# A change to a kernel

A Trainium2 kernel in raw Bass. Each change is traced through the code before it is run; then its result is given, and at the end why.

## The inputs

From the reference program:

~~~python
D_MODEL = 1024
BATCH = 1
SEQ = 2048
DEPTH = 1
CHUNK = 64
N_MIXERS = 3
EPS = 1e-6
GLA_HEADS = 4
GLA_DK = D_MODEL // (2 * GLA_HEADS)
GLA_DV = D_MODEL // GLA_HEADS
GLA_RANK = 16
GLA_TAU = 16.0
SSD_DINNER = 2 * D_MODEL
SSD_HEADDIM = 64
SSD_HEADS = SSD_DINNER // SSD_HEADDIM
SSD_GROUPS = 8
SSD_HPG = SSD_HEADS // SSD_GROUPS
SSD_DSTATE = 128
SSD_CONV = 4
S5_GROUP = 16
S5_GROUPS = D_MODEL // S5_GROUP
S5_STATE = 64
FFN_HIDDEN = ((-(-8 * D_MODEL // 3)) + 255) // 256 * 256
kernel_name = 'chunk_causal_hybrid_gla_ssd_s5'
~~~

The reference program's inputs, by name, type and shape:

~~~text
x: float32 [1, 2048, 1024]
norm_mix_g: float32 [1, 1024]
norm_ffn_g: float32 [1, 1024]
gla_w_in: float32 [1, 1024, 3088]
gla_w_a2: float32 [1, 16, 512]
gla_b_a: float32 [1, 512]
gla_norm_g: float32 [1, 1024]
gla_w_out: float32 [1, 1024, 1024]
ssd_w_in: float32 [0, 1024, 6176]
ssd_conv_w: float32 [0, 4, 4096]
ssd_conv_b: float32 [0, 4096]
ssd_dt_bias: float32 [0, 32]
ssd_a_log: float32 [0, 32]
ssd_d: float32 [0, 32]
ssd_norm_g: float32 [0, 2048]
ssd_w_out: float32 [0, 2048, 1024]
s5_log_dt: float32 [0, 64]
s5_a_re: float32 [0, 64, 64]
s5_a_im: float32 [0, 64, 64]
s5_b_re: float32 [0, 64, 64, 16]
s5_b_im: float32 [0, 64, 64, 16]
s5_c_re: float32 [0, 64, 16, 64]
s5_c_im: float32 [0, 64, 16, 64]
s5_d: float32 [0, 1024]
s5_w_glu: float32 [0, 1024, 2048]
ffn_w_gu: float32 [1, 1024, 5632]
ffn_w_down: float32 [1, 2816, 1024]
final_norm_g: float32 [1024]
~~~

## The kernel

This version passes the check below. Parts that the changes do not touch are left out, as marked.

~~~python
from contextlib import ExitStack
import concourse.bass as bass
from concourse import mybir
P = 128
F32 = mybir.dt.float32
F32R = mybir.dt.float32r
I32 = mybir.dt.int32
BF16 = mybir.dt.bfloat16
ALU = mybir.AluOpType
ACT = mybir.ActivationFunctionType
CHUNK = 64
EPS = 1e-6
# ... lines 13 to 15 left out
def gla_layer(nc, x, norm_mix_g, norm_ffn_g, w_in, w_a2, b_a, gla_norm_g, w_out, w_gu, w_down, final_norm_g, out):
    _, SEQ, D = x.shape
    RANK, QK = w_a2.shape[1], w_a2.shape[2]
# ... lines 19 to 23 left out
    T = 512
    NB = SEQ // T
    NT = T // P
    KD = D // P
    KV = VD // P
    HALF = D // 2
    UNIT = 512
    NP = HID // (2 * P)
    NS = SEQ // (2 * T)
# ... lines 33 to 43 left out
    with ExitStack() as ctx:
# ... lines 45 to 50 left out
        def sb(name, offset, shape, dt=F32):
            return nc.alloc_sbuf_tensor_at(name, shape, dt, offset=offset)
# ... lines 53 to 63 left out
        XS = region(16384)
        HH = region(16384)
        RING = region(24576)
        OT = region(32768)
        OG = region(4096)
        JUNK = region(2048)
        GFFN = region(4096)
# ... lines 71 to 87 left out
        assert end <= XS
        qf, qb, kf, kb = (qk_scaled[:, n, :] for n in range(4))
        softlog = qk_scaled
        xs = sb("xs", XS, [P, NT, D])
        h = sb("h", HH, [P, NT, D])
        ring_hi = sb("ring_hi", RING, [P, 4, UNIT], F32R)
        ring_lo = sb("ring_lo", RING + 8192, [P, 4, UNIT], F32R)
        raw = sb("raw", RING + 16384, [P, 2, 2, UNIT])
        oT_lo = sb("oT_lo", OT, [P, KV, T], F32R)
        oT_hi = sb("oT_hi", OT + 16384, [P, KV, T], F32R)
# ... lines 98 to 106 stand in the diff
        x_op = [sb(f"x_op{i}", xop_at[i], [P, 4, 2, T], F32R) for i in range(7)]
        w_raw = [sb(f"w_raw{n}", MIX + 90112 + 8192 * n, [P, 2048]) for n in range(2)]
        w_t2 = sb("w_t2", MIX + 81920, [P, UNIT])
        w_t3 = sb("w_t3", MIX + 81920 + 2048, [P, UNIT])
        op_at = [MIX + 86016, RING + 16384, RING + 20480, RING, RING + 4096, RING + 8192, RING + 12288]
        w_op = [sb(f"w_op{i}", op_at[i], [P, 2, UNIT], F32R) for i in range(7)]
        x1 = sb("x1", MIX + 106496, [P, T])
        u2 = sb("u2", MIX + 106496 + 2048, [P, T])
        u3 = sb("u3", JUNK, [P, T])
        x1b, u2b, u3b = (sb(f"{n}b", start, [P, T]) for n, start in (("x1", OG), ("u2", OG + 2048), ("u3", GFFN)))
        ct = sb("ct", OT, [P, T])
# ... lines 118 to 123 left out
        w_t2b = sb("w_t2b", GFFN, [P, UNIT])
        w_t3b = sb("w_t3b", GFFN + 2048, [P, UNIT])
        p1_sum = [sb(f"p1_sum{n}", start, [P, HALF])
                  for n, start in enumerate((MIX + 106496, MIX + 106496 + 2048, OT, JUNK))]
        junk_d = sb("junk_d", OT + 2048, [P, HALF], BF16)
        g_fin = sb("g_fin", OT + 4096, [P, D])
        acc = [[[sb(f"acc0_{th}{j}", (XS, HH)[th] + 4096 * j, [P, D]) for j in range(4)] for th in range(2)]]
        ht = [[sb(f"ht{n}", OT + 8192 + 4096 * n, [P, D]) for n in range(2)], [acc[0][th][1] for th in range(2)]]
        acc.append([[sb(f"acc1_{th}{j}", OT + 16384 + 4096 * (2 * j + th), [P, D]) for j in range(2)] +
                    [ht[0][th], acc[0][th][0]] for th in range(2)])
# ... lines 134 to 139 stand in the diff
        def sems(name, n):
            return [sem(f"{name}{i}") for i in range(n)]
        mix_loaded, wa_loaded, wa2_loaded, b_loaded, norms_loaded = (
            sem(n) for n in ("mix_loaded", "wa_loaded", "wa2_loaded", "b_loaded", "norms_loaded"))
        masks, wa_ready, pool_init, dve_init = (sem(n) for n in ("masks", "wa_ready", "pool_init", "dve_init"))
        h_loaded = sems("h_loaded", NT)
        x_loaded, h_stored = sem("x_loaded"), sem("h_stored")
        raw_loaded = sems("raw_loaded", 2)
        unit_hi, unit_split, unit_used = sem("unit_hi"), sems("unit_split", 4), sems("unit_used", 4)
        squared, variance_done, root_guess, newton_done, rstd_ready = (
            sem(n) for n in ("squared", "variance_done", "root_guess", "newton_done", "rstd_ready"))
        xs_ready, xs_turned, xT_hi_done, xT_lo_done, xf_done = (
            sem(n) for n in ("xs_ready", "xs_turned", "xT_hi_done", "xT_lo_done", "xf_done"))
        a_done, aT_hi_done, aT_done, z_done, z_abs, z_min, z_exp, z_log, z_sub, z_scan = (
            sem(n) for n in ("a_done", "aT_hi_done", "aT_done", "z_done", "z_abs", "z_min", "z_exp", "z_log", "z_sub",
                             "z_scan"))
        odd_kept, lend_done, ends_done, lc_ready, decays = (
            sem(n) for n in ("odd_kept", "lend_done", "ends_done", "lc_ready", "decays"))
        k_scaled, vr_done, v_hi_done, v_done, r_silu, r_done = (
            sem(n) for n in ("k_scaled", "vr_done", "v_hi_done", "v_done", "r_silu", "r_done"))
        kt_done, k_hi_done, k_tok_done, past_done, future_done, past_copied, scores_ready, scores_hi_done, scores_split \
            = (sem(n) for n in ("kt_done", "k_hi_done", "k_tok_done", "past_done", "future_done", "past_copied",
                                "scores_ready", "scores_hi_done", "scores_split"))
        ds_done, state_in_done, state_done, o_done, og_done, oT_done, oT_hi_done, oT_lo_done = (
            sem(n) for n in ("ds_done", "state_in_done", "state_done", "o_done", "og_done", "oT_done", "oT_hi_done",
                             "oT_lo_done"))
# ... lines 166 to 171 stand in the diff
        op_hi, op_ready, prod = sems("op_hi", 7), sems("op_ready", 7), sems("prod", 7)
        p1_kept, u2_done, u3_done, c22_done, c21_done, c12_done, c11_done, d21_done = (
            sem(n) for n in ("p1_kept", "u2_done", "u3_done", "c22_done", "c21_done", "c12_done", "c11_done",
                             "d21_done"))
        silu_done, hid_made, hid_hi, hid_lo = (sem(n) for n in ("silu_done", "hid_made", "hid_hi", "hid_lo"))
        stage_stored = sems("stage_stored", 4)
        hid_loaded = sems("hid_loaded", 7)
        fin_loaded, fin_added, fin_scaled, fin_summed = (
            sem(n) for n in ("fin_loaded", "fin_added", "fin_scaled", "fin_summed"))
        ht_loaded, out_stored = sems("ht_loaded", 2), sems("out_stored", 4)
        tail_weighed, tail_scaled = sem("tail_weighed"), sem("tail_scaled")
# ... lines 183 to 201 left out
        U_QUADS = 4 * NP
        BANK = (0, 1, 2, 1, 0, 1, 2)
# ... lines 204 to 209 left out
        slices, slice_of = [], {}
        for B in range(NS):
            for part, (p0, pairs) in enumerate(SLICES):
                quads = [U_QUADS + B * NP + p0 + j for j in range(pairs)]
# ... lines 214 to 218 left out
        SIDE_BY_SIDE = 2 * NP - 2
# ... lines 220 to 231 left out
        def lane_bank(n, l, i):
            return 4 * (l % 2) + BANK[i] if slices[n]["part"] == LAST_SLICE else 2 * l + BANK_D[i]
        def c11_count(lane):
            return lane // 2 + 1 if lane < U_QUADS else U_QUADS // 2 + lane - U_QUADS + 1
# ... lines 236 to 238 left out
        HID_ORDER = (5, 0, 2, 4, 3, 1, 6)
        X_GRANULES = ((0, 4), (1, 4), (0, 0), (0, 2), (0, 3), (0, 1), (1, 0), (1, 2), (1, 3), (1, 1), (0, 6), (0, 5),
                      (1, 6), (1, 5))
        X_SUMS = ((0, 2), (0, 3), (0, 1), (0, 6), (1, 2), (1, 3), (1, 1), (1, 6))
# ... lines 243 to 249 stand in the diff
                pair, up = (q // 2) % NP, q % 2
                view = buf[:, :].rearrange("p (kk m n) -> p kk m n", kk=2, m=4)
                start = up * HID + pair * 2 * P
                return [(view[:, kk, 2 * m:2 * m + 2, :], gu_w[:, 4 * kk + 2 * m:4 * kk + 2 * m + 2, start:start + 2 * P])
                        for kk in range(2) for m in range(2)]
            view = buf[:, :].rearrange("p (kk c n) -> p kk c n", kk=2, c=2)
            pair = (q - U_QUADS) % NP
# ... lines 257 to 265 left out
        def shaped(q, flat):
            return flat.rearrange("p (m n) -> p m n", m=4) if q < U_QUADS else flat
        def second(q):
            return q >= U_QUADS and slice_of[q][1] == 1
# ... lines 270 to 272 left out
        def operand(q, i):
            return w_op2[i] if second(q) else w_op[i]
        def source(q, i):
            b11, b12, b21, b22 = quarters(q)
# ... lines 277 to 286 stand in the diff
            s_1, s_2 = x_source(b, kg, 2), x_source(b, kg, 1)
            if i == 2:
                if kg == 0:
                    eng.wait_ge(xf_done, 2 * NT * (b + 1))
                else:
                    eng.wait_ge(xop_lo, PER_BLOCK * b + X_GRANULES.index((0, 2)) + 1)
                ins = eng.tensor_tensor(s_1, a21, a22, ALU.add)
            elif i == 3:
                ins = eng.tensor_tensor(a21, a11, a21, ALU.subtract)
            elif i == 1:
                eng.wait_ge(xs_sum, 8 * b + 4 * kg + 1)
                if kg == 1:
                    eng.wait_ge(xop_lo, PER_BLOCK * b + X_GRANULES.index((0, 1)) + 1)
                ins = eng.tensor_tensor(s_2, s_1, a11, ALU.subtract)
            else:
                eng.wait_ge(xs_sum, 8 * b + 4 * kg + 3)
                eng.wait_ge(xop_lo, PER_BLOCK * b + X_GRANULES.index((kg, 4)) + 1)
                ins = eng.tensor_tensor(a12, a12, s_2, ALU.subtract)
            ins.then_inc(xs_sum, 1)
# ... lines 306 to 311 left out
        def _(sp):
            def load_pair(i, p, parts):
                if i > 0:
                    sp.wait_ge(unit_split[2 * p], i)
                    sp.wait_ge(unit_split[2 * p + 1], i)
                for dst, src in parts:
                    sp.dma_start(dst, src).then_inc(raw_loaded[p], 16)
# ... lines 319 to 323 left out
            def load_quad(q):
                if q >= 2:
                    sp.wait_ge(op_ready[6], q - 1)
                for dst, src in raw_parts(q):
                    sp.dma_start(dst, src).then_inc(w_loaded[q % 2], 16)
            def store_hid(pair, n):
                number = 7 * pair + n
                sp.wait_ge(hid_lo, number + 1)
                sp.dma_start(hop[pair // NP, HID_ORDER[n], :, pair % NP, :, :], stage[number % 4][:, :, :].bitcast(F32))\
                    .then_inc(stage_stored[number % 4], 16)
            def load_hid(n, i):
                if n == 0:
                    sp.wait_ge(prod[i // 2], U_QUADS)
                else:
                    sp.wait_ge(prod[i], slices[n]["lane0"])
# ... lines 339 to 341 left out
            def load_ht(B, tile):
                if tile >= 2:
                    sp.wait_ge(fin_added, 8 * B + tile - 1)
                elif B == 1:
                    sp.wait_ge(out_stored[1], 2 * 16)
                sp.dma_start(ht[B][tile % 2][:, :], hres[tile_rows(B, tile), :]).then_inc(ht_loaded[tile % 2], 16)
            def store_out(B, th, j, scaled):
                sp.wait_ge(fin_scaled, scaled)
                sp.dma_start(out_tok[tile_rows(B, 4 * th + j), :], acc[B][th][j][:, :]).then_inc(out_stored[j], 16)
            for t in range(NT):
                sp.dma_start(h[:, t, :], x_tok[t * P:(t + 1) * P, :]).then_inc(h_loaded[t], 16)
            for part in range(6):
                sp.dma_start(wa2_raw[part * RANK:(part + 1) * RANK, :], w_a2[0]).then_inc(wa2_loaded, 16)
            for dst, src in ((g_ffn, norm_ffn_g), (g_gla, gla_norm_g)):
                sp.dma_start(dst[:, :], src.to_broadcast([P, src.shape[1]])).then_inc(norms_loaded, 16)
            def load_x(b):
                for t in range(NT):
                    sp.dma_start(xs[:, t, :], x_tok[b * T + t * P:b * T + (t + 1) * P, :]).then_inc(x_loaded, 16)
            def load_h(b):
                for t in range(NT):
                    sp.dma_start(h[:, t, :], x_tok[b * T + t * P:b * T + (t + 1) * P, :]).then_inc(h_loaded[t], 16)
            def store_h(b):
                for t in range(NT):
                    sp.wait_ge(wo_added, 2 * NT * b + NT + t + 1)
# ... lines 366 to 381 stand in the diff
                    load_pair(i, p, [(raw[:, p, :, 0:DV], v_w[:, k:k + 2, hd * DV:(hd + 1) * DV]),
                                     (raw[:, p, :, DV:], r_w[:, k:k + 2, hd * DV:(hd + 1) * DV])])
            def load_out(i, n):
                half, k2 = divmod(n, KV // 2)
                rows(i, n % 2, o_w, 2 * k2, half * HALF)
            for b in range(NB):
                for hd in range(H):
# ... lines 389 to 407 stand in the diff
                    if hd == 0 and b > 0:
                        store_h(b - 1)
                i = b * ROUNDS + ROUND_OUT
# ... lines 411 to 417 left out
            sp.wait_ge(h_stored, 16 * NT * NB)
            for t in range(NT):
                sp.wait_ge(xs_turned, NT * turn_ffn(NB - 1) + t + 1)
                load_op(0, 5, t)
# ... lines 422 to 429 stand in the diff
                        if i == 0:
                            wait_operands(NB)
                        sp.wait_ge(prod[i], 2 * NP)
                        for m in range(4):
                            load_op(1, i, m)
                if pair >= 2:
                    for n in range(4):
                        store_hid(pair - 2, n)
                    load_quad(2 * pair)
                    for n in range(4, 7):
                        load_next_half(n - 4)
# ... lines 441 to 446 stand in the diff
            for n in range(4):
                store_hid(before_end, n)
            load_quad(U_QUADS)
            for n in range(4, 7):
                store_hid(before_end, n)
            load_quad(U_QUADS + 1)
            for n, part in enumerate(slices):
                B = part["B"]
                if n > 1:
                    for q in part["quads"]:
                        load_quad(q)
                if part["part"] == 0:
                    granules = 7 * NP * (B + 1)
                    for slot in range(4):
                        sp.wait_ge(stage_stored[slot], 16 * ((granules - slot + 3) // 4))
# ... lines 462 to 465 left out
                for at, i in enumerate(order):
# ... lines 467 to 471 left out
                    if n > 0 and before["B"] == 1 and before["part"] == 0:
                        for number in {3: (0,), 4: (1, 2), 5: (3, 4), 6: (5,)}.get(at, ()):
                            store_out(0, number % 2, 1 + number // 2, 3 + number)
                    if n > 0 and before["part"] + 1 in HT_PARTS and at == 6:
                        for number in range(2):
                            load_ht(before["B"], 4 * HT_PARTS.index(before["part"] + 1) + number)
# ... lines 478 to 485 stand in the diff
                        sp.wait_ge(stage_stored[slot], 16 * ((7 * NP * NS - slot + 3) // 4))
            for j in range(4):
                store_out(1, 0, j, 8 + j + 1)
            for j in range(4):
                sp.wait_ge(out_stored[j], 16 * 4)
        @block.gpsimd
        def _(pool):
            def step(ins):
                pool_steps[0] += 1
                ins.then_inc(pool_init, 1)
# ... lines 496 to 569 left out
            for n, part in enumerate(slices):
                quads = part["quads"]
# ... lines 572 to 584 left out
            def weigh(j, out_half, squares):
                pool.wait_ge(squared, SQUARES["fin", 1, j] + squares)
                cols = slice(out_half * HALF, (out_half + 1) * HALF)
# ... lines 588 to 593 left out
        def _(pe):
# ... lines 595 to 598 left out
            def column_units(i, p, out):
                for k in range(KD):
# ... lines 601 to 603 left out
                    cols = slice((k % 4) * P, (k % 4 + 1) * P)
                    ins = three(out, ring_hi[:, u, cols], ring_lo[:, u, cols], xT_hi[:, k, :], xT_lo[:, k, :],
# ... lines 606 to 608 left out
            def row_unit(i, u, l_hi, l_lo, k, bank0, first, last, done=None):
                pe.wait_ge(unit_split[u], i + 1)
                for t in range(NT):
                    tok = slice(t * P, (t + 1) * P)
                    ins = three(ps[:, bank0 + t, :], l_hi[:, k, tok], l_lo[:, k, tok], ring_hi[:, u, :],
# ... lines 614 to 617 left out
            def turn_rows(t, bank0):
                for k in range(KD):
                    ins = pe.transpose(ps[:, bank0 + k // 4, (k % 4) * P:(k % 4 + 1) * P],
# ... lines 621 to 639 left out
            def low_rank(n, bank):
# ... lines 641 to 645 left out
                for k in range(KD):
                    ins = pe.matmul(ps[0:6 * RANK, bank, :], wa_for_lo[:, k, :], xT_lo[:, k, :], start=False,
# ... lines 648 to 656 left out
            def vr_last_units(i):
                for t in range(NT):
                    tok = slice(t * P, (t + 1) * P)
                    for u in (2, 3):
                        if t == 0:
                            pe.wait_ge(unit_split[u], i + 1)
                        ins = three(ps[:, 2 + t, :], xT_hi[:, 4 + u, tok], xT_lo[:, 4 + u, tok], ring_hi[:, u, :],
# ... lines 664 to 668 left out
            def make_scores(n):
                pe.wait_ge(k_scaled, 2 * (n + 1))
                for t in range(NT):
                    tok = slice(t * P, (t + 1) * P)
                    ins = pe.transpose(ps[:, 0, tok], kf[:, tok], ident[:, :])
# ... lines 674 to 678 left out
                for t in range(NT):
                    tok = slice(t * P, (t + 1) * P)
                    ins = pe.matmul(ps[:, 6, tok], kf[:, tok], qf[:, tok], start=True, stop=True)
# ... lines 682 to 684 left out
                for t in range(NT):
                    tok = slice(t * P, (t + 1) * P)
                    ins = pe.matmul(ps[:, 7, tok], kb[:, tok], qb[:, tok], start=True, stop=True)
# ... lines 688 to 709 left out
            def turn_o(n):
                pe.wait_ge(og_done, NT * (n + 1))
                for j in range(2):
                    for t in range(NT):
                        ins = pe.transpose(ps[:, 6 + j, t * P:(t + 1) * P], og[:, t, j * P:(j + 1) * P], ident[:, :])
# ... lines 715 to 746 left out
            for b in range(NB):
# ... lines 748 to 797 left out
                for t in range(NT):
                    tok = slice(t * P, (t + 1) * P)
                    for u in range(4):
                        if t == 0:
                            pe.wait_ge(unit_split[u], i + 1)
                        ins = three(ps[:, 4 + t, :], oT_hi[:, 4 + u, tok], oT_lo[:, 4 + u, tok], ring_hi[:, u, :],
# ... lines 804 to 817 left out
            def u_product(q, i):
# ... lines 819 to 822 left out
                for m in range(4):
                    cols = slice(m * P, (m + 1) * P)
                    ins = three(ps[:, 3 * (q % 2) + BANK[i], :], w_op[i][:, 0, cols], w_op[i][:, 1, cols],
# ... lines 826 to 872 left out
            def lane_product(n, l, i):
# ... lines 874 to 876 left out
                for j in range(pairs):
                    w = (w_op, w_op2)[j][i]
                    ins = three(ps[:, lane_bank(n, l, i), :], hid[i][:, j, 0, tok], hid[i][:, j, 1, tok], w[:, 0, :],
# ... lines 880 to 892 left out
        def _(act):
            def split_hi(dst, src):
                return act.activation(dst, src, ACT.Copy)
# ... lines 896 to 919 left out
            def decay_ends(n, part):
                heads, _ = gate_parts(n)[part]
# ... lines 922 to 932 left out
            def turned_result(b, t):
                act.wait_ge(xs_turned, NT * turn_ffn(b) + t + 1)
                for j in range(2):
                    act.activation(xf[b // (NB - 1)][j][:, :, t * P:(t + 1) * P],
                                   ps[:, result_banks(b, t) + j, :].rearrange("p (k n) -> p k n", n=P),
                                   ACT.Copy).then_inc(xf_done, 1)
            def result_hi(b, n):
                kg, i = X_GRANULES[n]
                tile, stored, before = x_place(b, n)
                if (kg, i) in X_SUMS:
                    act.wait_ge(xs_sum, 8 * b + X_SUMS.index((kg, i)) + 1)
                else:
                    act.wait_ge(xf_done, 2 * NT * b + (2 * NT if i == 5 else NT))
                if before > 0:
                    act.wait_ge(stored, 16 * before)
                split_hi(tile[:, :, 0, :], x_source(b, kg, i)).then_inc(xop_hi, 1)
            def result_store(b, n):
                kg, i = X_GRANULES[n]
                tile, stored, _ = x_place(b, n)
                act.wait_ge(xop_lo, PER_BLOCK * b + n + 1)
# ... lines 953 to 958 stand in the diff
                    square(SQUARES[b, "ffn"], t, h[:, t, :])
                root(ROOTS[b, "ffn"] + two, slice(2 * two, 2 * two + 2))
            def head(b, hd, under_vr, under_o):
# ... lines 962 to 964 left out
                split_hi(k_hi[:, :], ps[:, 0, :]).then_inc(k_hi_done, 1)
# ... lines 966 to 970 left out
                split_hi(scores_hi[:, :, :], scores[:, :, :]).then_inc(scores_hi_done, 1)
                under_vr()
                for j in range(2):
# ... lines 974 to 977 left out
                    split_hi(v_hi[:, 2 * j:2 * j + 2, :], ps[:, 2 + 2 * j:4 + 2 * j, 0:DV]).then_inc(v_hi_done, 1)
# ... lines 979 to 1076 left out
            def op_split(q, i):
                if i == 0 or i == 4 or i == 6:
                    act.wait_ge(w_loaded[q % 2], 64 * (q // 2 + 1))
                else:
                    act.wait_ge({1: t2_done, 2: t1_done, 3: t3_done, 5: t4_done}[i], q + 1)
                if second(q) and slice_of[q][0] == 0:
                    if i > 0:
                        act.wait_ge(prod[3 if i <= 2 else 4], U_QUADS)
                elif q > 0:
                    act.wait_ge(prod[i], lanes_before(q))
                elif 1 <= i <= 2:
                    for u in range(4):
                        act.wait_ge(unit_split[u], NB * ROUNDS)
                elif i >= 3:
                    for u in range(4):
                        act.wait_ge(unit_used[u], NB * ROUNDS)
                split_hi(shaped(q, operand(q, i)[:, 0, :]), source(q, i)).then_inc(op_hi[i], 1)
# ... lines 1094 to 1098 left out
            def gate_silu(pair, n):
                tile, bank, ready, count = ((g22, None, c22_done, 2 * pair + 1), (g11, 0, prod[4], 2 * pair + 1),
                                            (g21, None, c21_done, 2 * pair + 1), (g12, None, c12_done, 2 * pair + 1))[n]
                act.wait_ge(ready, count)
# ... lines 1103 to 1106 left out
            def hidden_hi(pair, n):
                number = 7 * pair + n
                act.wait_ge(hid_made, number + 1)
                if number >= 4:
                    act.wait_ge(stage_stored[number % 4], 16 * (number // 4))
                split_hi(stage[number % 4][:, 0, :], (g22, g11, s1, g12, g21, s2, s4)[n][:, :]).then_inc(hid_hi, 1)
# ... lines 1113 to 1117 left out
            op_split(0, 2)
            norm_result(NB - 1, 0)
            op_split(0, 3)
            op_split(0, 4)
            copy_p1(0)
            norm_result(NB - 1, 1)
            turned_result(NB - 1, 0)
            op_split(0, 5)
            turned_result(NB - 1, 1)
            op_split(0, 6)
# ... lines 1128 to 1167 stand in the diff
                            hidden_hi(pair, (4, 7, 9).index(at))
                elif q % 2 == 1:
                    for i in range(4):
# ... lines 1171 to 1176 stand in the diff
                    if q != SIDE_BY_SIDE + 1:
# ... lines 1178 to 1189 stand in the diff
                    op_split(q + 1, 1)
                    op_split(q + 1, 2)
                    if q == SIDE_BY_SIDE:
                        copy_p1(q + 1)
                    hidden_hi(pair - 1, 4)
# ... lines 1195 to 1200 stand in the diff
                    op_split(q + 1, 5)
# ... lines 1202 to 1207 stand in the diff
                done, out_half, th = ((u3_done, 1, 1), (c11_done, 0, 0), (c21_done, 0, 1), (c12_done, 1, 0))[number]
                lane = slices[len(SLICES) * B + LAST_SLICE]["lane0"] + j
                act.wait_ge(done, c11_count(lane) if done is c11_done else lane + 1)
                act.wait_ge(squared, SQUARES["fin", B, j] + number)
                act.activation(junk_d[:, :], acc[B][th][j][:, out_half * HALF:(out_half + 1) * HALF], ACT.Square,
                               accum_out=(sumsq, sumsq_b)[out_half][:, 2 * j + th:2 * j + th + 1]).then_inc(squared, 1)
            def root_of(B, j):
                root(ROOTS["fin", B, j], slice(2 * j, 2 * j + 2))
# ... lines 1216 to 1254 left out
        def _(dve):
            def split_lo(dst, src, hi):
                return dve.tensor_tensor(dst, src, hi.bitcast(F32), ALU.subtract)
# ... lines 1258 to 1303 left out
            def keep_ends(n, part):
                heads, _ = gate_parts(n)[part]
# ... lines 1306 to 1310 left out
            def from_border(n, part):
# ... lines 1312 to 1315 left out
                dve.tensor_tensor(chunks[:, tiles, 0, :], chunks[:, tiles, 0, :],
                                  lend[:, tiles].unsqueeze(2).to_broadcast([P, tiles.stop - tiles.start, CHUNK]),
                                  ALU.subtract).then_inc(lc_ready, 1)
            def add_tile(b, half, t):
# ... lines 1320 to 1324 left out
                dve.tensor_tensor(part, part, ps[:, 4 * half + t, :], ALU.add).then_inc(wo_added, 1)
# ... lines 1326 to 1342 left out
                                  g_gla[:, hd * DV:(hd + 1) * DV].unsqueeze(1).to_broadcast([P, NT, DV]),
                                  ALU.mult).then_inc(r_done, 1)
            def result_lo(b, n):
                kg, i = X_GRANULES[n]
# ... lines 1347 to 1352 stand in the diff
                        dve.wait_ge(h_loaded[n], 16 * (b + 1))
                for t in range(NT):
                    add_tile(b, 1, t)
                if b == NB - 1:
                    for n in range(3):
                        dve.wait_ge(xop_stored[n], 16 * PER_SLOT[n] * b)
                for two in range(2):
                    cols = slice(2 * two, 2 * two + 2)
                    variance_of(D, SQUARES[b, "ffn"] + 2 * two + 2, cols)
                    root(ROOTS[b, "ffn"] + two, cols)
# ... lines 1363 to 1370 left out
            def head(b, hd, under_vr, under_o):
# ... lines 1372 to 1375 left out
                split_lo(k_lo[:, :], ps[:, 0, :], k_hi[:, :]).then_inc(k_tok_done, 1)
# ... lines 1377 to 1385 left out
                split_lo(scores_lo[:, :, :], scores[:, :, :], scores_hi[:, :, :]).then_inc(scores_split, 1)
# ... lines 1387 to 1425 left out
            for step, t in (("variance", 0), ("root", 0), ("scale", 0), ("variance", 1), ("root", 1), ("scale", 1),
                            ("variance", 2), ("root", 2), ("scale", 2), ("scale", 3), ("split", 0), ("split", 1),
                            ("split", 2), ("split", 3)):
                cols = slice(t, t + 1) if t < 2 else slice(2, NT)
# ... lines 1430 to 1461 left out
            def lane_22(lane, dst):
                dve.wait_ge(u3_done, lane + 1)
                dve.wait_ge(prod[2], lane + 1)
                dve.tensor_tensor(dst[:, :], ps[:, 3 * (lane % 2) + 2, :], lane_tiles(lane)[2][:, :], ALU.add)\
                    .then_inc(c22_done, 1)
# ... lines 1467 to 1479 left out
            def hidden_lo(pair, n):
                number = 7 * pair + n
# ... lines 1482 to 1535 left out
            def sum_1(pair):
                dve.wait_ge(d21_done, pair + 1)
                dve.tensor_tensor(s1[:, :], g21[:, :], g22[:, :], ALU.add).then_inc(hid_made, 1)
            def sum_3(pair):
                dve.tensor_tensor(g21[:, :], g11[:, :], g21[:, :], ALU.subtract).then_inc(hid_made, 1)
            def sum_2(pair):
                dve.wait_ge(hid_made, 7 * pair + 3)
                dve.tensor_tensor(s2[:, :], s1[:, :], g11[:, :], ALU.subtract).then_inc(hid_made, 1)
            def sum_4(pair):
# ... lines 1545 to 1584 stand in the diff
                    sum_2(pair - 1)
                    lane_u3(lane)
                    lane_22(lane, g22)
                    hidden_lo(pair - 1, 4)
                    lane_u2(lane + 1)
# ... lines 1590 to 1593 left out
                    lane_u3(lane + 1)
                    hidden_lo(pair - 1, 6)
                    dve.wait_ge(hid_made, 7 * (pair - 1) + 7)
                    lane_12(lane, g12)
# ... lines 1598 to 1603 stand in the diff
                    hidden_lo(pair - 1, 4)
                    hidden_lo(pair - 1, 5)
                    sum_4(pair - 1)
                    dve.wait_ge(hid_lo, 7 * (pair - 1) + 5)
                    lane_21(lane, g21)
# ... lines 1609 to 1618 stand in the diff
                lane_21(lane + 1, ct)
# ... lines 1620 to 1625 stand in the diff
                sum_3(pair)
            def place(n, l, out_half, th):
                return acc[slices[n]["B"]][th][l][:, out_half * HALF:(out_half + 1) * HALF]
            def gather(n, l, i):
                B, part, lane = slices[n]["B"], slices[n]["part"], slices[n]["lane0"] + l
                bank = ps[:, lane_bank(n, l, i), :]
                dve.wait_ge(prod[i], lane + 1)
                if i == 0 and part > SUMMED_TO[l]:
                    for out_half, th in ((0, 1), (1, 1), (1, 0)):
                        dst = place(n, l, out_half, th)
                        ins = dve.tensor_tensor(dst, dst, bank, ALU.add)
                    ins.then_inc(p1_kept, 1)
                    return
                if i == 0:
                    dst, done = p1_sum[l][:, :], p1_kept
                    if n == 0 and l == 2:
                        dve.wait_ge(hid_made, 7 * (U_QUADS // 2 - 1) + 4)
# ... lines 1643 to 1665 left out
                if part == 0 and i in (0, 1, 3, 4, 5):
                    ins = dve.tensor_copy(dst, bank)
                else:
                    ins = dve.tensor_tensor(dst, dst, bank, ALU.add)
# ... lines 1670 to 1674 left out
            def spread_p1(n, l, number):
                out_half, th = ((0, 1), (1, 1), (1, 0))[number]
# ... lines 1677 to 1683 left out
            def variance_fin(B, j):
                cols = slice(2 * j, 2 * j + 2)
# ... lines 1686 to 1698 left out
            for n, part in enumerate(slices):
                B = part["B"]
# ... lines 1701 to 1778 left out
~~~

## The check

Each version is built for the chip and then run in the instruction-level simulator with its race detector on. The run must end, and the outputs must be finite and agree with the reference within bounds. A version can fail by a data race, a semaphore race, a deadlock, NaN or inf, wrong values, a read of memory that it has not written, or a refusal by the build. The simulator fills memory that was never written with NaN and refuses most reads of bytes that still belong to an earlier tile. The race detector takes semaphore waits and drains, with what follows from them, as order. Queue order serves between TensorE's matmuls and transposes, except in the row-tile case below; on another engine it does not order a compute instruction's write after an earlier compute instruction's read, whatever the distance. It also counts as data races, when nothing orders them, two engines on one PSUM bank and 32-partition quadrant, reads included; two matmuls from different row tiles of one tiling mode into one bank and quadrant; and two Pool instructions in which different Q7 cores both read or both write the same 16 partitions, the cores being counted from each operand's start partition. A wait on an engine's compute instruction covers its earlier compute instructions. Most reads of SBUF or PSUM bytes last written under another tensor's name are refused, padding included.

## Change 1, to the kernel above

~~~diff
--- before.py
+++ after.py
@@ -98,9 +98,10 @@
         og = sb("og", OG, [P, NT, DV])
         xf = [[sb(f"xf{n}{kh}", start, [P, 4, T]) for kh, start in enumerate(starts)]
               for n, starts in enumerate(((OT + 8192, OT + 24576), (OT, OT + 8192)))]
-        x_stage = [[sb(f"x_stage{n}{m}", start, [P, 2, 2, T // 2], F32R) for m, start in enumerate(starts)]
-                   for n, starts in enumerate(((XS, XS + 4096, XS + 8192), (OT + 16384, OT + 20480, GFFN)))]
-        x_sum = [sb(f"x_sum{n}", start, [P, 2, 2, T // 2]) for n, start in enumerate((XS + 12288, OG))]
+        x_stage = [sb(f"x_stage{m}", XS + 4096 * m, [P, 2, 2, T // 2], F32R) for m in range(3)]
+        x_sum = sb("x_sum", XS + 12288, [P, 2, 2, T // 2])
+        x_in = sb("x_in", OG, [P, 2, T])
+        x_late = [sb(f"x_late{n}", GFFN + 2048 * n, [P, 2, T // 2], F32R) for n in range(2)]
         junk = sb("junk", JUNK, [P, D], BF16)
         g_ffn = sb("g_ffn", GFFN, [P, D])
         xop_at = [MIX + 16384 * i for i in range(5)] + [XS, HH]
@@ -134,6 +135,7 @@
         xop = nc.dram_tensor("xop", [NS, 7, P, 4, 2, T], F32)
         hop = nc.dram_tensor("hop", [NS, 7, P, NP, 2, T], F32)
         hres = nc.dram_tensor("hres", [SEQ, D], F32)
+        xlate = nc.dram_tensor("xlate", [4, P, 2, T], F32)
         ps = ctx.enter_context(nc.psum_tensor("ps", [P, 8, UNIT], F32))
         def sem(name):
             return ctx.enter_context(nc.semaphore(name))
@@ -166,6 +168,7 @@
         wo_done, wo_added = sem("wo_done"), sem("wo_added")
         xs_sum, xop_hi, xop_lo = sem("xs_sum"), sem("xop_hi"), sem("xop_lo")
         xop_stored = sems("xop_stored", 3)
+        xf_stored, x_in_loaded = sem("xf_stored"), sem("x_in_loaded")
         op_loaded = sems("op_loaded", 7)
         w_loaded = sems("w_loaded", 2)
         t1_done, t2_done, t3_done, t4_done = (sem(f"t{n}_done") for n in (1, 2, 3, 4))
@@ -243,7 +246,7 @@
         PER_BLOCK = len(X_GRANULES)
         PER_SLOT = (5, 5, 4)
         def x_place(b, n):
-            return x_stage[b // (NB - 1)][n % 3], xop_stored[n % 3], b * PER_SLOT[n % 3] + n // 3
+            return x_stage[n % 3], xop_stored[n % 3], b * PER_SLOT[n % 3] + n // 3
         def raw_parts(q):
             buf = w_raw[q % 2]
             if q < U_QUADS:
@@ -277,10 +280,17 @@
             t2, t3 = sums_of(q)
             return (b11, t2, b12, t3, b21, b21, b22)[i]
         def x_source(b, kg, i):
-            a11, a12, a21, a22 = (xf[b // (NB - 1)][kh][:, 2 * kg:2 * kg + 2, th * (T // 2):(th + 1) * (T // 2)]
+            a11, a12, a21, a22 = (xf[0][kh][:, 2 * kg:2 * kg + 2, th * (T // 2):(th + 1) * (T // 2)]
                                   for th in range(2) for kh in range(2))
-            sums = x_sum[b // (NB - 1)]
-            return (a11, sums[:, 1, :, :], sums[:, 0, :, :], a21, a12, a22, a12)[i]
+            return (a11, x_sum[:, 1, :, :], x_sum[:, 0, :, :], a21, a12, a22, a12)[i]
+        LATE = (4, 5, 0, 3, 2, 1, 6)
+        LATE_FROM, LATE_SUMS = PER_BLOCK * (NB - 1), 8 * (NB - 1)
+        LATE_AT = {4: (1, 0), 5: (1, 1), 0: (0, 0), 3: (0, 1), 2: (1, 1), 1: (0, 0), 6: (1, 0)}
+        def x_late_source(i):
+            kh, th = LATE_AT[i]
+            return x_in[:, kh, th * (T // 2):(th + 1) * (T // 2)]
+        def late_stored(slot, count):
+            return 16 * (PER_SLOT[slot] * (NB - 1) + count)
         def result_sum(eng, b, n):
             kg, i = X_SUMS[n]
             a11, a12, a21, a22 = (x_source(b, kg, m) for m in (0, 4, 3, 5))
@@ -366,16 +376,18 @@
                     sp.dma_start(hres[b * T + t * P:b * T + (t + 1) * P, :], h[:, t, :]).then_inc(h_stored, 16)
             def load_op(B, i, m):
                 sp.dma_start(x_op[i][:, m, :, :].bitcast(F32), xop[B, i, :, m, :, :]).then_inc(op_loaded[i], 16)
-            def store_result(b, n):
-                kg, i = X_GRANULES[n]
-                tile, stored, _ = x_place(b, n)
-                sp.wait_ge(xop_lo, PER_BLOCK * b + n + 1)
-                cols = slice((b % 2) * T // 2, (b % 2 + 1) * T // 2)
-                sp.dma_start(xop[b // 2, i, :, 2 * kg:2 * kg + 2, :, cols],
-                             tile[:, :, :, :].bitcast(F32)).then_inc(stored, 16)
+            def load_late(k):
+                if k == 0:
+                    sp.wait_ge(xf_stored, 2 * 16)
+                else:
+                    sp.wait_ge(xop_lo, LATE_FROM + len(LATE) * k)
+                sp.dma_start(x_in[:, :, :], xlate[k]).then_inc(x_in_loaded, 16)
             def wait_operands(blocks):
                 for n in range(3):
-                    sp.wait_ge(xop_stored[n], 16 * PER_SLOT[n] * blocks)
+                    if blocks < NB:
+                        sp.wait_ge(xop_stored[n], 16 * PER_SLOT[n] * blocks)
+                    elif n < 2:
+                        sp.wait_ge(xop_stored[n], late_stored(n, 2 * len(LATE)))
             def load_vr(i, hd, n):
                 for p in range(2):
                     k = 4 * n + 2 * p
@@ -389,19 +401,18 @@
                     i = b * ROUNDS + 3 * hd
                     columns(i, 0, q_w, hd * DK)
                     columns(i, 1, k_w, hd * DK)
-                    if hd == 1 and b == NB - 1:
-                        sp.wait_ge(lc_ready, NB + 1)
-                        load_quad(0)
-                        load_quad(1)
                     load_vr(i + 1, hd, 0)
                     if hd == 1 and b > 0:
                         sp.wait_ge(h_stored, 16 * NT * b)
                         sp.wait_ge(xs_ready, NT * (turn_ffn(b - 1) + 1))
                         load_h(b)
+                    load_vr(i + 2, hd, 1)
                     if hd == H - 1 and 0 < b < NB - 1:
                         wait_operands(b)
                         load_x(b + 1)
-                    load_vr(i + 2, hd, 1)
+                    if hd in (1, 2) and b == NB - 1:
+                        sp.wait_ge(lc_ready, NB + 1)
+                        load_quad(hd - 1)
                     if hd == 0 and b == 0:
                         sp.wait_ge(xs_turned, NT)
                         load_x(1)
@@ -422,8 +433,9 @@
                 load_op(0, 6, t)
                 if t == 2:
                     load_quad(2)
-            for n in range(PER_BLOCK):
-                store_result(NB - 1, n)
+            sp.wait_ge(xf_done, 2 * NT * NB)
+            for kh in range(2):
+                sp.dma_start(xlate[:, :, kh, :].rearrange("k p t -> p k t"), xf[1][kh][:, :, :]).then_inc(xf_stored, 16)
             for pair in range(1, U_QUADS // 2):
                 def load_next_half(i):
                     if pair == NP:
@@ -441,6 +453,8 @@
                         store_hid(pair - 2, n)
                 load_next_half(3)
                 load_quad(2 * pair + 1)
+                if pair <= 4:
+                    load_late(pair - 1)
                 for i in (4, 5, 6):
                     load_next_half(i)
             before_end, end = U_QUADS // 2 - 2, U_QUADS // 2 - 1
@@ -478,8 +492,9 @@
                 if n == 0:
                     for m in range(7):
                         store_hid(end, m)
-                        if m in (2, 4):
-                            load_quad(slices[1]["quads"][m // 2 - 1])
+                        if m == 2:
+                            for q in slices[1]["quads"]:
+                                load_quad(q)
                     sp.dma_start(g_fin[:, :], final_norm_g.rearrange("(a n) -> a n", a=1).to_broadcast([P, D]))\
                         .then_inc(fin_loaded, 16)
                     for slot in range(4):
@@ -953,6 +968,20 @@
                 cols = slice((b % 2) * T // 2, (b % 2 + 1) * T // 2)
                 act.dma_start(xop[b // 2, i, :, 2 * kg:2 * kg + 2, :, cols],
                               tile[:, :, :, :].bitcast(F32)).then_inc(stored, 16)
+            def late_hi(k, n):
+                i, number = LATE[n], len(LATE) * k + n
+                if i in (4, 5, 0):
+                    act.wait_ge(x_in_loaded, 16 * (k + 1))
+                else:
+                    act.wait_ge(xs_sum, LATE_SUMS + 4 * k + {2: 1, 3: 2, 1: 3, 6: 4}[i])
+                if number >= 2:
+                    act.wait_ge(xop_stored[number % 2], late_stored(number % 2, number // 2))
+                split_hi(x_late[number % 2][:, 0, :], x_late_source(i)).then_inc(xop_hi, 1)
+            def late_store(k, n):
+                number = len(LATE) * k + n
+                act.wait_ge(xop_lo, LATE_FROM + number + 1)
+                act.dma_start(xop[NS - 1, LATE[n], :, k, :, T // 2:], x_late[number % 2][:, :, :].bitcast(F32))\
+                    .then_inc(xop_stored[number % 2], 16)
             def norm_result(b, two):
                 for t in (2 * two, 2 * two + 1):
                     act.wait_ge(wo_added, 2 * NT * b + NT + t + 1)
@@ -1128,40 +1157,28 @@
             turned_result(NB - 1, 2)
             op_split(1, 0)
             turned_result(NB - 1, 3)
-            op_split(1, 1)
-            result_hi(NB - 1, 0)
-            op_split(1, 2)
-            result_hi(NB - 1, 1)
-            result_hi(NB - 1, 2)
-            op_split(1, 3)
+            for i in range(1, 4):
+                op_split(1, i)
             gate_silu(0, 0)
             gate_silu(0, 1)
             op_split(1, 4)
-            result_hi(NB - 1, 3)
-            result_hi(NB - 1, 4)
-            result_hi(NB - 1, 5)
             op_split(1, 5)
             copy_p1(1)
             gate_silu(0, 2)
-            result_hi(NB - 1, 6)
             op_split(1, 6)
             gate_silu(0, 3)
             for q in range(1, U_QUADS):
                 pair = q // 2
                 if q != 1 and q != SIDE_BY_SIDE + 1:
                     copy_p1(q)
+                late = pair - 1 if 1 <= pair <= 4 else None
+                if late is None and pair == 5 and q % 2 == 0:
+                    late_store(3, 6)
+                elif late is not None and late > 0 and q % 2 == 0:
+                    late_store(late - 1, 6)
                 if q == 1:
-                    op_split(2, 0)
-                    for n in (7, 8, 9):
-                        result_hi(NB - 1, n)
-                    op_split(2, 1)
-                    for n in (10, 11):
-                        result_hi(NB - 1, n)
-                    op_split(2, 2)
-                    for n in (12, 13):
-                        result_hi(NB - 1, n)
-                    op_split(2, 3)
-                elif q == U_QUADS - 1:
+                    act.wait_ge(xf_stored, 2 * 16)
+                if q == U_QUADS - 1:
                     for at, (i, j) in enumerate(made_in(0)):
                         op_split(U_QUADS + j, i)
                         if at in (4, 7, 9):
@@ -1171,6 +1188,12 @@
                         op_split(q + 1, i)
                         if q == SIDE_BY_SIDE + 1 and i == 0:
                             hidden_hi(pair, 0)
+                        if late is not None and i == 1:
+                            late_hi(late, 2)
+                            late_hi(late, 3)
+                    if late is not None:
+                        late_store(late, 2)
+                        late_store(late, 3)
                 if q == U_QUADS - 1:
                     pass
                 elif q % 2 == 1:
@@ -1178,12 +1201,20 @@
                         hidden_hi(pair, 0)
                     op_split(q + 1, 4)
                     hidden_hi(pair, 1)
-                    if q == 1:
-                        for n in range(3):
-                            act.wait_ge(xop_stored[n], 16 * PER_SLOT[n] * NB)
+                    if q == SIDE_BY_SIDE + 1:
+                        hidden_hi(pair, 2)
+                    if late is not None:
+                        late_hi(late, 4)
+                        late_hi(late, 5)
                     op_split(q + 1, 5)
                     op_split(q + 1, 6)
-                    hidden_hi(pair, 2)
+                    if late is not None:
+                        late_store(late, 4)
+                        late_store(late, 5)
+                    if q != SIDE_BY_SIDE + 1:
+                        hidden_hi(pair, 2)
+                    if late is not None:
+                        late_hi(late, 6)
                 else:
                     op_split(q + 1, 0)
                     hidden_hi(pair - 1, 3)
@@ -1195,6 +1226,9 @@
                     hidden_hi(pair - 1, 5)
                     op_split(q + 1, 3)
                     gate_silu(pair, 0)
+                    if late is not None:
+                        late_hi(late, 0)
+                        late_hi(late, 1)
                     op_split(q + 1, 4)
                     gate_silu(pair, 1)
                     hidden_hi(pair - 1, 6)
@@ -1202,6 +1236,9 @@
                     gate_silu(pair, 2)
                     op_split(q + 1, 6)
                     gate_silu(pair, 3)
+                    if late is not None:
+                        late_store(late, 0)
+                        late_store(late, 1)
             pair = U_QUADS // 2 - 1
             hidden_hi(pair, 3)
             def square_of(B, j, number):
@@ -1347,6 +1384,27 @@
                 tile = x_place(b, n)[0]
                 dve.wait_ge(xop_hi, PER_BLOCK * b + n + 1)
                 split_lo(tile[:, :, 1, :], x_source(b, kg, i), tile[:, :, 0, :]).then_inc(xop_lo, 1)
+            def late_lo(k, n):
+                number = len(LATE) * k + n
+                dve.wait_ge(xop_hi, LATE_FROM + number + 1)
+                tile = x_late[number % 2]
+                split_lo(tile[:, 1, :], x_late_source(LATE[n]), tile[:, 0, :]).then_inc(xop_lo, 1)
+            def late_sum(k, n):
+                a11, a12, a21, a22 = (x_late_source(i) for i in (0, 4, 3, 5))
+                if n == 0:
+                    dve.wait_ge(xop_lo, LATE_FROM + len(LATE) * k + 2)
+                    ins = dve.tensor_tensor(a22, a21, a22, ALU.add)
+                elif n == 1:
+                    dve.wait_ge(xs_sum, LATE_SUMS + 4 * k + 1)
+                    ins = dve.tensor_tensor(a21, a11, a21, ALU.subtract)
+                elif n == 2:
+                    dve.wait_ge(xs_sum, LATE_SUMS + 4 * k + 2)
+                    dve.wait_ge(xop_lo, LATE_FROM + len(LATE) * k + 3)
+                    ins = dve.tensor_tensor(a11, a22, a11, ALU.subtract)
+                else:
+                    dve.wait_ge(xs_sum, LATE_SUMS + 4 * k + 3)
+                    ins = dve.tensor_tensor(a12, a12, a11, ALU.subtract)
+                ins.then_inc(xs_sum, 1)
             def norm_result(b):
                 if b > 0:
                     for n in range(NT):
@@ -1545,40 +1603,18 @@
                 dve.wait_ge(hid_made, 7 * pair + 6)
                 dve.tensor_tensor(s4[:, :], g12[:, :], s2[:, :], ALU.subtract).then_inc(hid_made, 1)
             for pair in range(U_QUADS // 2):
-                last = NB - 1
                 lane = 2 * pair
+                late = pair - 1 if 1 <= pair <= 4 else None
                 if pair == 0:
                     lane_u2(lane)
                     lane_u3(lane)
-                    result_lo(last, 0)
-                    result_lo(last, 1)
                     lane_22(lane, g22)
-                    result_lo(last, 2)
-                    result_sum(dve, last, 0)
-                    result_lo(last, 3)
-                    result_sum(dve, last, 1)
-                    result_lo(last, 4)
-                    result_sum(dve, last, 2)
-                    result_lo(last, 5)
                     lane_21(lane, g21)
-                    result_lo(last, 6)
                     lane_12(lane, g12)
                     dve.wait_ge(c12_done, 1)
                     lane_u2(lane + 1)
-                    result_sum(dve, last, 3)
-                    result_sum(dve, last, 4)
                     lane_u3(lane + 1)
-                    lane_22(lane + 1, ct)
-                    result_lo(last, 7)
-                    result_sum(dve, last, 5)
-                    result_lo(last, 8)
-                    result_sum(dve, last, 6)
-                    result_lo(last, 9)
-                    result_sum(dve, last, 7)
-                    result_lo(last, 10)
-                    result_lo(last, 11)
-                    result_lo(last, 12)
-                    result_lo(last, 13)
+                    dve.wait_ge(xf_stored, 2 * 16)
                 elif lane == SIDE_BY_SIDE:
                     lane_u2(lane)
                     hidden_lo(pair - 1, 3)
@@ -1598,6 +1634,8 @@
                 else:
                     lane_u2(lane)
                     hidden_lo(pair - 1, 3)
+                    if 2 <= pair <= 5:
+                        late_lo(pair - 2, 6)
                     sum_2(pair - 1)
                     lane_u3(lane)
                     lane_22(lane, g22)
@@ -1609,10 +1647,18 @@
                     hidden_lo(pair - 1, 6)
                     dve.wait_ge(hid_made, 7 * (pair - 1) + 7)
                     lane_12(lane, g12)
+                    if late is not None:
+                        late_lo(late, 0)
+                        late_lo(late, 1)
+                        late_sum(late, 0)
+                        late_sum(late, 1)
                     lane_u2(lane + 1)
                     lane_u3(lane + 1)
-                if pair > 0:
-                    lane_22(lane + 1, ct)
+                lane_22(lane + 1, ct)
+                if late is not None:
+                    late_lo(late, 2)
+                    late_lo(late, 3)
+                    late_sum(late, 2)
                 times_gate(pair, g22, 1, c22_done, hid_made)
                 times_11(pair)
                 hidden_lo(pair, 0)
@@ -1620,6 +1666,10 @@
                 times_gate(pair, g21, 3, c21_done, d21_done)
                 sum_1(pair)
                 hidden_lo(pair, 1)
+                if late is not None:
+                    late_lo(late, 4)
+                    late_lo(late, 5)
+                    late_sum(late, 3)
                 lane_12(lane + 1, ct)
                 times_gate(pair, g12, 4, c12_done, hid_made)
                 hidden_lo(pair, 2)
~~~

### Trace

1. The hunks, in order.
- Tiles: `x_stage` becomes three tiles at XS; one `x_sum` at XS+12288; new `x_in` (OG, 4096 bytes) and `x_late` (GFFN, 2 × 2048 bytes).
- DRAM `xlate` [4, P, 2, T]; semaphores `xf_stored`, `x_in_loaded`.
- `x_place`, `x_source`: index 0 only. New `LATE`, `LATE_AT`, `late_stored`.
- SP: `store_result` goes; `load_late`; `wait_operands(NB)` waits on slots 0 and 1 only; `load_quad(0)` and `load_quad(1)` move to heads 1 and 2, after `load_vr`; `xf[1]` is stored to `xlate`; `load_late(pair - 1)` in pairs 1 to 4; `load_quad` for slice 1 moves to m == 2.
- ACT: `late_hi`, `late_store`; block 3's `result_hi` calls go; late calls are put into the q loop; the wait on `xop_stored` becomes a wait on `xf_stored`.
- DVE: `late_lo`, `late_sum`; block 3's `result_lo`/`result_sum` calls go; late calls are put into the pair loop.

2. Constants: NB = 4, NT = 4, NS = 2, HID = 2816, NP = 11, U_QUADS = 44, SIDE_BY_SIDE = 20. LATE_FROM = 14·3 = 42, LATE_SUMS = 24.

3. Layout of the spill. `xlate[:, :, kh, :].rearrange("k p t -> p k t")` is [128, 4, 512], as is `xf[1][kh]`. `x_in[:, kh, :]` then holds row k of `xf[1][kh]`. `late_store` writes `xop[1, i, :, k, :, 256:]` from [128, 2, 256], the columns that block 3 used. Shapes agree.

4. Do the in-place sums keep the old values? a11, a12, a21, a22 sit at (kh, th) = (0,0), (1,0), (0,1), (1,1). Sum 0 makes a22 = a21 + a22 after `xop_lo` 42+7k+2, when granules 4 and 5 are split. Sum 1 makes a21 = a11 − a21 after sum 0. Sum 2 makes a11 = s1 − a11 after granule 0 (count +3). Sum 3 makes a12 = a12 − s2. `LATE_AT` places 2 at (1,1), 1 at (0,0) and 6 at (1,0). These are the same formulas as `result_sum`, and each overwrite follows a wait for its readers.

5. Is `ct` (OT) written over `xf[1][0]` too early? DVE has `dve.wait_ge(xf_stored, 2 * 16)` before `lane_22(lane + 1, ct)` in pair 0. SP issues both stores after `xf_done` 32, which ACT reaches in `turned_result(NB - 1, 3)`. SP's earlier `load_quad(2)` waits for `op_ready[6]` 1, fed by quad 0. No cycle here.

6. Slot 2 of `xop_stored` is no longer waited for in `wait_operands(NB)`. It has 3·4 stores by then, total 192. DVE's `norm_result(NB - 1)` waits for `16 * PER_SLOT[n] * b` with b = 3, which is 192, and DVE's later increments carry that to SP. Closed.

7. Slots of `x_late` in round k = 0: number 2 waits for `xop_stored[0]` ≥ 16·(15+1) = 256, the total after store 0. Number 6 waits for 16·18 = 288, after stores 0, 2 and 4. The counts are full totals.

8. Pair 1 (late = 0) by hand, ACT against DVE. ACT at q = 2 issues `late_hi(0,0)` and `late_hi(0,1)` after `x_in_loaded` 16, and after `gate_silu(1,3)` it stores both. DVE splits them after `lane_12(2)`, which is what `gate_silu(1,3)` needs. At q = 3 ACT does `late_hi(0,2)`, `late_hi(0,3)`, and DVE answers after `lane_22(3, ct)`. Then come hidden 0 and 1, late 4 and 5, hidden 2, and `late_hi(0,6)`, which needs `xs_sum` 28 from `late_sum(0,3)`. DVE has issued that before `lane_12(3, ct)`. Pair 1 runs through; `xop_hi` reaches 49 and `xop_lo` 48.

9. Who makes `xop_lo` 49? Only `late_lo(0, 6)`, placed in DVE's pair 2: `lane_u2(lane)`, `hidden_lo(pair - 1, 3)`, then `if 2 <= pair <= 5: late_lo(pair - 2, 6)`. So DVE must pass `hidden_lo(1, 3)` first.

10. Where does ACT need 49? At q = 4, pair = 2, late = 1, the branch `elif late is not None and late > 0 and q % 2 == 0: late_store(late - 1, 6)` runs right after `copy_p1(4)`. With number = 6 it does `act.wait_ge(xop_lo, 42 + 6 + 1)` = 49. ACT's queue stops there until DVE's `late_lo(0, 6)`.

11. Can DVE pass `hidden_lo(1, 3)` meanwhile? That is granule 7·1+3 = 10: the low half of `stage[2]`, the source minus the high half. The high half is written by ACT's `hidden_hi(1, 3)`, which increments `hid_hi` to 11. ACT's pair 1 calls at q = 3 cover n = 0, 1, 2 only. n = 3 comes at q = 4, in the even branch: `op_split(q + 1, 0)`, `hidden_hi(pair - 1, 3)`. That stands after the `late_store` of step 10 in the same stream. The wait line inside `hidden_lo` is left out, but a subtraction that reads ACT's high half needs `hid_hi` ≥ 11, and `hid_hi` has no other evident use.

12. Could another engine break the ring? SP's `load_late(1)` also waits for `xop_lo` 49. Pool and PE increment neither `xop_lo` nor `hid_hi`. The Trainium skill states that ScalarE and VectorE queues are strict FIFO, so ACT cannot run `hidden_hi(1, 3)` past the blocked wait, nor DVE `late_lo(0, 6)` past its own. The ring is ACT: `xop_lo` 49, then `hid_hi` 11; DVE: `hid_hi` 11, then `xop_lo` 49.

13. Other places, briefly. `load_quad(0)` and `load_quad(1)` have only the `lc_ready` wait in front and no operand wait. `x_in` at OG shares bytes with `x1b` and `u2b`, and `x_late` with `u3b`, `w_t2b` and `w_t3b`; the lane map of those is left out, and the late work would end by pair 5, before lane 20. `load_quad` for slice 1 at m == 2 would come long after pair 2.

14. Weighing: the data arithmetic and the slot counts hold. The ring at pair 2 is met on every schedule, because it follows from program order on two in-order engines. Nothing earlier was found that races or is refused. The forecast is a stop in the simulator with ACT in `late_store(0, 6)` and DVE in `hidden_lo(1, 3)`. The one reserve is the unprinted wait in `hidden_lo`.

Verdict before the run: it deadlocks (chance of passing: 4 in 100).

### Result

The version deadlocked.

~~~text
DeadlockException: Deadlock detected!
simulate(): machine quiescent with 45 timeline(s) still parked — deadlock:
  core 0 I-17403: parked on SemWait { wait: SyncWait { sync_type: semaphore, id: 178, ant_name: Some("xop_lo"), wait_mode: sem_ge_imm, wait_value: Some(49), wait_reg: None }, receive_overhead_ns: 4 }
  core 0 I-21359: parked on SemWait { wait: SyncWait { sync_type: semaphore, id: 228, ant_name: Some("hid_hi"), wait_mode: sem_ge_imm, wait_value: Some(11), wait_reg: None }, receive_overhead_ns: 7 }
  core 0 I-3322: parked on SemWait { wait: SyncWait { sync_type: semaphore, id: 197, ant_name: Some("op_hi0"), wait_mode: sem_ge_imm, wait_value: Some(6), wait_reg: None }, receive_overhead_ns: 35 }
[cut]
~~~

## Trying a fix

Step 12 names this ring: ACT's `late_store(0, 6)` is parked on `xop_lo` 49, and DVE is parked on `hid_hi` 11, which fits `hidden_lo(1, 3)`. The repair must let DVE run `late_lo(0, 6)` first; its high half precedes ACT's stop.

~~~diff
--- before.py
+++ after.py
@@ -1634,7 +1634,7 @@
                 else:
                     lane_u2(lane)
-                    hidden_lo(pair - 1, 3)
                     if 2 <= pair <= 5:
                         late_lo(pair - 2, 6)
+                    hidden_lo(pair - 1, 3)
                     sum_2(pair - 1)
                     lane_u3(lane)
~~~

`late_hi(k, 6)` ends ACT's odd quad, before the blocking `late_store`, so DVE's wait for `xop_hi` can be met. DVE stood past `lane_u2(4)` already, so `xop_lo` reaches 49 and ACT goes on to `hidden_hi(1, 3)`. The same order serves pairs 3 to 5, and no count or tile changes. What remains is a later fault that the stop hid: the reuse of OG and GFFN, or slice 1's `load_quad` calls at m == 2. That risk is moderate. Chance of passing: 77 in 100.

The patched version failed with a data race.

~~~text
RaceCondition: Single-core race (core 0)
WRITE(u3b_129) without proper synchronization with prior op READ(x_late0_102) that updates xop_stored0 to 464, but this WRITE only waited on xop_stored0 >= 448. The prior op is SDMA packets on HWDGE queue of Activation (qActDynamicHW) engines 0,1,2,3,4,5,6,7,8,9,10,11,12,13,14,15 (#91 on engine 0).
Prior Instruction I-17731 : ACT DMACopy wait:S[xop_lo]>=69 out=[dt.float32@xop_set+4197632:[[4096, 128], [512, 2], [1, 256]]] in=[dt.float32@x_late0_102_set:[[512, 128], [256, 2], [1, 256]]] queue=qActDynamicHW mode=Copy oob_is_err=True cce_op=AluOpType.bypass single_packet=False ant_dge_precooked=True  update:S[xop_stored0]+=16
[cut]
~~~

### A second try, on top of the first

The first fault is gone: ACT has passed `xop_lo` 49 and issued a store that waits for 69, and a race that the stop hid now shows. That store is `late_store(3, 5)`, since 42 + 26 + 1 = 69; number 26 reads `x_late[0]`. It is slot 0's fourteenth late store, so it raises `xop_stored[0]` to 16·(15 + 14) = 464. `u3b` starts at GFFN, on the same 2048 bytes. Its write, likely DVE's `lane_u3` in the `SIDE_BY_SIDE` branch, knows only 448, which `late_hi(3, 5)` waited for. `xop_lo` orders the store's start, not its end, and `wait_operands(NB)` on SP comes only at pair 11. The change put `x_late` there without a wait for its last stores. DVE must wait for both slots' full late totals; at that branch every late store has been issued. The message is cut.

~~~diff
--- before.py
+++ after.py
@@ -1617,4 +1617,6 @@
                     dve.wait_ge(xf_stored, 2 * 16)
                 elif lane == SIDE_BY_SIDE:
+                    for n in range(2):
+                        dve.wait_ge(xop_stored[n], late_stored(n, 2 * len(LATE)))
                     lane_u2(lane)
                     hidden_lo(pair - 1, 3)
~~~

Both waits ask for 464, the final total of slots 0 and 1, so the last reads of GFFN end before `u3b` is written. ACT issues its last late store at q = 10, ten quads ahead of lane 20, and needs nothing from DVE's pair 10 for it, so no ring arises. The reserves are a left-out lane map that might use `u3b` earlier, and a further hidden fault near slice 1's `load_quad` calls. Chance of passing: 77 in 100.

The patched version passed the check.

The last run confirms both hunks together on this check; the patched version was not run on a chip. The first hunk was run alone and took ACT past `xop_lo` 49, up to the race. The second was run on top of the first, with its two waits together. They cure both faults and keep the spill. "The repair must let DVE run `late_lo(0, 6)` first" is too strong: by the printed order, moving ACT's `late_store` behind `hidden_hi(pair - 1, 3)` would open the ring too. "DVE must wait for both slots" is too strong for the race reported: `u3b` covers slot 0's bytes only. Slot 1's bytes are those of `w_t3b`, whose first write stands in left-out lines, so whether the wait on slot 1 is needed at that place cannot be read here. The writer and place were guesses at left-out lines.

## Why change 1 failed

The rule for the ring is the code's program order together with the Trainium skill, which calls the ScalarE and VectorE queues strict FIFO. On a chip the two waits would be just as unsatisfiable, so it would hang there too (not run).

The rule for the race: a DMA's read of its source is known to be over by its completion count, not by the wait that let it start.

Before the change block 3 had no late granules. Its stores were issued by SP, and ACT waited at q = 1 for the full `xop_stored` totals of all three slots, far ahead of lane 20. The change took that wait away.

The trace in hindsight. The forecast was right. Steps 9 to 12 decided it. Recounted: 42 + 7 = 49, 7 + 3 + 1 = 11, 16·16 = 256, 16·18 = 288.

Step 11 inferred the wait inside `hidden_lo`, whose line is left out; the first message's `hid_hi` 11 bears it out.

Step 13 was too short: "the late work would end by pair 5" speaks of issue. The printed `late_hi` waits do not cover the last two stores, numbers 26 and 27. The second run reported number 26 against `u3b`, and the patched version, with a wait for both slots, passed.

To carry over. When deferred work is threaded through two in-order engine streams, check for each new wait that the increment it needs is not issued by the other engine behind something this engine issues only after that wait. Then check that the last DMAs on each reused buffer are waited for before its bytes are written again, under whatever name.
